# A change to a kernel

A Trainium2 kernel in raw Bass. Each change is traced through the code before it is run; then its result is given, and at the end why.

## The inputs

From the reference program:

~~~python
D_MODEL = 1024
BATCH = 1
SEQ = 512
DEPTH = 2
GRID_W = 64
Q_BLOCK = 128
HEAD_DIM = 64
EPS = 1e-6
A_HEADS = 8
A_KV_HEADS = 2
A_GROUP = A_HEADS // A_KV_HEADS
A_WIDTH = A_HEADS * HEAD_DIM
A_KV_WIDTH = A_KV_HEADS * HEAD_DIM
ROPE_THETA = 10000.0
B_WIDTH = D_MODEL // 2
B_GROUPS = 8
CONV_WIDTH = 31
EVEN_IN = A_WIDTH + 2 * A_KV_WIDTH + 2 * B_WIDTH
EVEN_MIX = A_WIDTH + B_WIDTH
C_HEADS = 8
C_HEAD_DIM = D_MODEL // (2 * C_HEADS)
C_WIDTH = 2 * C_HEADS * C_HEAD_DIM
ODD_IN = 3 * C_WIDTH
REL_BUCKETS = 32
REL_MAX_DIST = 128
MOE_GROUPS = 4
MOE_PER_GROUP = 8
MOE_EXPERTS = MOE_GROUPS * MOE_PER_GROUP
MOE_TOPK = 2
MOE_HIDDEN = 512
MOE_BLOCK = 128
N_EVEN = (DEPTH + 1) // 2
N_ODD = DEPTH // 2
kernel_name = 'hybrid_gqa_conformer_diffattn_hmoe_encoder'
_drawn_inputs = setup_inputs
def setup_inputs(seed: int = 0) -> dict:
    key = jax.random.key(seed)
    ks = jax.random.split(key, 32)
    f32 = jnp.float32
    def nrm(k, shape, scale):
        return jax.random.normal(k, shape, f32) * scale
    def gain(k, shape):
        return 1.0 + 0.02 * jax.random.normal(k, shape, f32)
    D = D_MODEL
    return {
        'x': jax.random.normal(ks[0], (BATCH, SEQ, D), f32),
        'norm_mix': gain(ks[1], (DEPTH, D)),
        'norm_ffn': gain(ks[2], (DEPTH, D)),
        'norm_final': gain(ks[3], (D,)),
        'ev_w_in': nrm(ks[4], (N_EVEN, D, EVEN_IN), D ** -0.5),
        'ev_q_norm': gain(ks[5], (N_EVEN, HEAD_DIM)),
        'ev_k_norm': gain(ks[6], (N_EVEN, HEAD_DIM)),
        'ev_conv_w': nrm(ks[7], (N_EVEN, CONV_WIDTH, B_WIDTH), CONV_WIDTH ** -0.5),
        'ev_conv_b': nrm(ks[8], (N_EVEN, B_WIDTH), 0.02),
        'ev_gn_g': gain(ks[9], (N_EVEN, B_WIDTH)),
        'ev_gn_b': nrm(ks[10], (N_EVEN, B_WIDTH), 0.02),
        'ev_w_out': nrm(ks[11], (N_EVEN, EVEN_MIX, D), EVEN_MIX ** -0.5),
        'od_w_in': nrm(ks[12], (N_ODD, D, ODD_IN), D ** -0.5),
        'od_lam_q1': nrm(ks[13], (N_ODD, C_HEAD_DIM), 0.1),
        'od_lam_k1': nrm(ks[14], (N_ODD, C_HEAD_DIM), 0.1),
        'od_lam_q2': nrm(ks[15], (N_ODD, C_HEAD_DIM), 0.1),
        'od_lam_k2': nrm(ks[16], (N_ODD, C_HEAD_DIM), 0.1),
        'od_subln': gain(ks[17], (N_ODD, 2 * C_HEAD_DIM)),
        'od_w_out': nrm(ks[18], (N_ODD, C_WIDTH, D), C_WIDTH ** -0.5),
        'rel_bias': nrm(ks[19], (REL_BUCKETS, C_HEADS), 0.5),
        'moe_w_group': nrm(ks[20], (DEPTH, D, MOE_GROUPS), D ** -0.5),
        'moe_b_group': nrm(ks[21], (DEPTH, MOE_GROUPS), 0.01),
        'moe_w_expert': nrm(ks[22], (DEPTH, D, MOE_EXPERTS), D ** -0.5),
        'moe_b_expert': nrm(ks[23], (DEPTH, MOE_EXPERTS), 0.01),
        'moe_w1': nrm(ks[24], (DEPTH, MOE_EXPERTS, D, MOE_HIDDEN), D ** -0.5),
        'moe_w3': nrm(ks[25], (DEPTH, MOE_EXPERTS, D, MOE_HIDDEN), D ** -0.5),
        'moe_w2': nrm(ks[26], (DEPTH, MOE_EXPERTS, MOE_HIDDEN, D), MOE_HIDDEN ** -0.5),
    }
def setup_inputs(seed=0):
    import zlib
    import numpy as np
    out = dict(_drawn_inputs(seed))
    spreads = {}
    factors = {'norm_final': 9.07,
     'ev_q_norm': 5.047,
     'ev_k_norm': 4.614,
     'moe_b_group': 15.189,
     'od_subln': 3.725,
     'moe_b_expert': 2.721}
    for name, (base, spread) in spreads.items():
        noise = np.random.default_rng([zlib.crc32(name.encode()), seed]).standard_normal(out[name].shape)
        drawn = base * np.exp(spread * noise) if base else spread * noise
        out[name] = __import__('jax').numpy.asarray(drawn.astype(out[name].dtype))
    for name, factor in factors.items():
        out[name] = (out[name] * factor).astype(out[name].dtype)
    return out
~~~

## The kernel

This version passes the check below. Parts that the changes do not touch are left out, as marked.

~~~python
import math
P = 128
T, D = 512, 1024
TT, KD = T // P, D // P
DEPTH = 2
HD = 64
A_HEADS, A_KV = 8, 2
A_HEADS_PER_KV = A_HEADS // A_KV
CONV_W = 31
C_HEADS = 8
NG, NPG, NE = 4, 8, 32
FH = 512
FK = FH // P
HH = FH // 2
SLOT = 64
NBLK = NE + 2 * T // SLOT
RING = 3
LAM_INIT = 0.8 - 0.6 * math.exp(-0.3 * 1)
NB_L0, NB_L1 = 6, 8
REL = 1024
RB_W = T + 3 * P
# ... lines 22 to 28 stand in the diff
C_W = _at
P_COLS = {}
_at = 0
# ... lines 32 to 37 left out
def build(nc, x, consts, params, bucket, norm_final, ev_w_in, ev_w_out, od_w_in, od_w_out, w1, w3, w2, out):
# ... lines 39 to 42 left out
    I32, U32 = mybir.dt.int32, mybir.dt.uint32
    ALU, ACT, AX = mybir.AluOpType, mybir.ActivationFunctionType, mybir.AxisListType.X
    ctx = ExitStack()
    with ctx:
        base = (nc.sbuf_base + 127) // 128 * 128
        size_of = {F32: 4, F32R: 4, BF16: 2, I32: 4, U32: 4}
        class Region:
            def __init__(self, at, size):
                self.at, self.end = at, at + size
            def take(self, name, shape, dt=F32):
                n = size_of[dt]
                for s in shape[1:]:
                    n *= s
                n = (n + 31) // 32 * 32
                t = nc.alloc_sbuf_tensor_at(name, shape, dt, offset=self.at)
                self.at += n
                assert self.at <= self.end, name
                return t
        KB = 1024
# ... lines 62 to 66 left out
        ring_at = rows_at + 16 * KB
        tail_at = ring_at + 144 * KB
        tail_size = nc.sbuf_usable_end - tail_at
        X = keep.take("X", [P, TT, D])
        CT = keep.take("CT", [P, C_W])
# ... lines 72 to 75 left out
        def cst(name):
            a, w = C_COLS[name]
            return CT[:, a:a + w]
# ... lines 79 to 82 left out
        HN = rows.take("HN", [P, TT, D])
        PT = Region(rows_at, 16 * KB).take("PT", [P, 2, TT, T])
# ... lines 85 to 87 left out
        xg = xg2[0:SLOT, :]
        xT = mw.take("xT", [P, KD, SLOT])
        hh2 = mw.take("hh2", [P, FH])
        hh = hh2[0:SLOT, :]
        sgate = mw.take("sgate", [P, FH])
        hT = mw.take("hT", [P, FK, SLOT])
        ysb = mw.take("ysb", [P, 512])
        ring = Region(ring_at, 144 * KB)
        W13, W2 = [], []
        for s in range(RING):
# ... lines 98 to 104 stand in the diff
        raw0 = m0.take("raw0", [P, 2, 4, 512])
        whi0, wlo0 = m0.take("whi0", [P, 4, 512], F32R), m0.take("wlo0", [P, 4, 512], F32R)
        zqk = m0.take("zqk", [P, TT, 640])
# ... lines 108 to 111 left out
        ctmp = Region(ring_at + 96 * KB, 8 * KB).take("ctmp", [P, 4, T])
        qT0 = m0.take("qT0", [P, 4, T])
        zeros = m0.take("zeros", [P, T])
# ... lines 115 to 126 left out
        tl = Region(tail_at, tail_size)
        bkt = tl.take("bkt", [32, REL])
        line = tl.take("line", [8, REL])
        tl = Region(tail_at, tail_size)
        P0 = tl.take("P0", [P, 3, T])
        tl = Region(tail_at, tail_size)
        Am = tl.take("Am", [P, 2, T])
        osq = tl.take("osq", [P, T])
        msum = tl.take("msum", [P, 2, T])
# ... lines 136 to 141 stand in the diff
        ssum = sm.take("ssum", [P, 64])
        rsum = sm.take("rsum", [P, 64])
        ssq = sm.take("ssq", [P, 40])
        gc = sm.take("gc", [P, 2, TT, HD])
        gs = sm.take("gs", [P, 2, TT, HD])
        sm = Region(small_at, 8 * KB)
# ... lines 148 to 151 left out
        gi = sm.take("gi", [P, TT, 8], U32)
        em = sm.take("em", [P, TT, 8])
        ei = sm.take("ei", [P, TT, 8], U32)
        r4 = sm.take("r4", [P, 12, TT])
        ohg = sm.take("ohg", [P, TT, NG])
        elw = sm.take("elw", [P, TT, NG, NPG])
        elg = sm.take("elg", [P, TT, NPG])
# ... lines 159 to 182 stand in the diff
        s_const, s_bkt, s_gfin = sem("s_const"), sem("s_bkt"), sem("s_gfin")
        s_x = [sem(f"s_x_{t}") for t in range(TT)]
        s_line_mm, s_line, s_line_st = sem("s_line_mm"), sem("s_line"), sem("s_line_st")
        s_lam = sem("s_lam")
        s_sq, s_rstd, s_hn, s_htps, s_hi, s_lo = (sem(n) for n in ("s_sq", "s_rstd", "s_hn", "s_htps", "s_hi", "s_lo"))
        s_raw = [sem("s_raw0"), sem("s_raw1")]
        s_uhi, s_ulo, s_used = sem("s_uhi"), sem("s_ulo"), sem("s_used")
        s_gdone = sem("s_gdone")
        s_gfree = [sem("s_gfree0"), sem("s_gfree1")]
        s_tab, s_tab2, s_zero0, s_conv, s_convd = sem("s_tab"), sem("s_tab2"), sem("s_zero0"), sem("s_conv"), sem("s_convd")
        s_kvT, s_kvtr = sem("s_kvT"), sem("s_kvtr")
        s_cprod, s_cadd, s_convp = sem("s_cprod"), sem("s_cadd"), sem("s_convp")
        s_zsq, s_zss, s_zrs, s_zn, s_r2, s_rope = (sem(n) for n in ("s_zsq", "s_zss", "s_zrs", "s_zn", "s_r2", "s_rope"))
        s_qktr, s_qk = sem("s_qktr"), sem("s_qk")
        s_gmean, s_gcen, s_gsq, s_gvar, s_grs, s_gnr, s_gy = (sem(n) for n in ("s_gmean", "s_gcen", "s_gsq", "s_gvar", "s_grs", "s_gnr", "s_gy"))
        s_s = [sem("s_s0"), sem("s_s1")]
        s_mx = [sem("s_mx0"), sem("s_mx1")]
        s_nmx = [sem("s_nmx0"), sem("s_nmx1")]
        s_exp = [sem("s_exp0"), sem("s_exp1")]
        s_rs = [sem("s_rs0"), sem("s_rs1")]
        s_pn = [sem("s_pn0"), sem("s_pn1")]
        s_tr = [sem("s_tr0"), sem("s_tr1")]
        s_pt = [sem("s_pt0"), sem("s_pt1")]
        s_o = [sem("s_o0"), sem("s_o1")]
        s_cathi = [sem("s_cathi0"), sem("s_cathi1")]
        s_cat = [sem("s_cat0"), sem("s_cat1")]
        s_ps2, s_kz, s_kzz, s_wb = sem("s_ps2"), sem("s_kz"), sem("s_kzz"), [sem("s_wb0"), sem("s_wb1")]
        s_osb, s_osq, s_ms, s_ors, s_on = (sem(n) for n in ("s_osb", "s_osq", "s_ms", "s_ors", "s_on"))
        s_hfa, s_hfd = sem("s_hfa"), sem("s_hfd")
        s_oln, s_orms = sem("s_oln"), sem("s_orms")
        s_mix = [sem("s_mix0"), sem("s_mix1")]
        def sems2(name):
            return [sem(f"{name}_{l}") for l in range(DEPTH)]
        s_hnst, s_lgps, s_lgT, s_lgtr, s_rt, s_M, s_gexp, s_rank, s_cnt, s_nb, s_bst, s_sel, s_idx, s_tabs = (
            sem(n) for n in ("s_hnst", "s_lgps", "s_lgT", "s_lgtr", "s_rt", "s_M", "s_gexp", "s_rank", "s_cnt", "s_nb", "s_bst",
                             "s_sel", "s_idx", "s_tabs"))
        s_w13 = [[sem(f"s_w13_{l}_{s}") for s in range(RING)] for l in range(DEPTH)]
        s_w2 = [[sem(f"s_w2_{l}_{s}") for s in range(RING)] for l in range(DEPTH)]
# ... lines 221 to 229 stand in the diff
        groups = [(ev_in, 0, 512), (ev_in, 512, 256), (ev_in, 1280, 512), (ev_in, 768, 512),
                  (ev_out, 0, 512), (ev_out, 512, 512),
                  (od_in, 0, 512), (od_in, 512, 512), (od_in, 1024, 512), (od_in, 1536, 512),
                  (od_in, 2048, 512), (od_in, 2560, 512), (od_out, 0, 512), (od_out, 512, 512)]
        FEATURE_MAJOR = {1, 2, 3, 6, 7, 8, 9}
        def stage(G):
            return (raw0, whi0, wlo0) if G < NB_L0 else (raw1, whi1, wlo1)
# ... lines 237 to 246 left out
        def split_hi(act, G, k):
# ... lines 248 to 257 left out
            act.activation(whi[:, u % 4, 0:w], raw[:, c % 2, k % 4, 0:w], ACT.Copy).then_inc(s_uhi, 1)
        def split_lo(dve, G, k):
# ... lines 260 to 263 left out
            dve.tensor_tensor(wlo[:, u % 4, 0:w], raw[:, c % 2, k % 4, 0:w],
                              whi[:, u % 4, 0:w].bitcast(F32), ALU.subtract).then_inc(s_ulo, 1)
        def dense(pe, G, hi, lo, after=None, chunk=None):
# ... lines 267 to 271 left out
            for k in range(KD):
# ... lines 273 to 276 left out
                for a in range(n_banks):
                    b = B[4 * (G % 2) + a][:, :]
                    t = slice(a * P, a * P + P)
                    for n, (wp, xp) in enumerate(((whi, hi), (wlo, hi), (whi, lo))):
# ... lines 281 to 284 left out
                        last = pe.matmul(b, lhsT, rhs, start=(k == 0 and n == 0), stop=(k == KD - 1 and n == 2))
                    if k == KD - 1:
                        last.then_inc(s_gdone, 4 // n_banks)
                if k < KD - 1:
                    last.then_inc(s_used, 1)
# ... lines 290 to 294 left out
        def bcast(ap, n):
            return ap.unsqueeze(2).broadcast_to([ap.shape[0], ap.shape[1], n])
# ... lines 297 to 305 left out
        def _(sp):
            for t in range(TT):
                sp.dma_start(X[:, t, :], x[0, t * P:t * P + P, :]).then_inc(s_x[t], 16)
            sp.dma_start(CT[:, :], consts).then_inc(s_const, 16)
# ... lines 310 to 313 left out
            def load_w13(l, s, e):
                src = slice(e, e + 1) if isinstance(e, int) else bass.ds(e, 1)
                for j, w in enumerate((w1, w3)):
                    sp.dma_start(W13[s][:, j, :, :], w[l, src].rearrange("e (k p) f -> p (e k) f", p=P)
                                 ).then_inc(s_w13[l][s], 16)
            def load_w2(l, s, e):
# ... lines 320 to 325 stand in the diff
                        load_group(sp, G)
                        if G == 2:
                            sp.wait_ge(s_line, 2)
                            sp.dma_start(line_dram, line[:, :]).then_inc(s_line_st, 16)
                        if G == 3:
                            load_w13(0, 0, 0)
                else:
                    tot = sp.snap(sp.value_load(blkI[0:1, NE:NE + 1], min_val=NE, max_val=NBLK))
# ... lines 334 to 339 stand in the diff
                            for h in range(2):
                                load_bias(sp, h)
                    for h in range(2, C_HEADS):
                        sp.wait_ge(s_mx[1], 8 * (h - 1))
                        load_bias(sp, h)
                    load_group(sp, NB_L0 + NB_L1 - 1)
# ... lines 346 to 351 stand in the diff
                load_w13(l, 2, 2)
                sp.wait_ge(s_gdone, 4 * (NB_L0 if l == 0 else NB_L0 + NB_L1))
                if l == 1:
# ... lines 355 to 360 stand in the diff
                sp.wait_ge(s_lgps, l + 1)
                sp.wait_ge(s_xg[l], 16)
                load_w2(l, 2, 2)
                sp.wait_ge(s_bst, 2 * l + 2)
                def refill(s, e):
                    done = sp.snap(sp.value_load(blkI[0:1, slice(e - 2, e - 1) if isinstance(e, int) else bass.ds(e - 2, 1)],
                                                 min_val=1, max_val=NBLK))
# ... lines 368 to 371 left out
                with sp.Fori(1, NE // RING) as i:
                    for s in range(RING):
                        refill(s, sp.snap(i * RING + s))
                for e in range(NE // RING * RING, NE):
# ... lines 376 to 381 stand in the diff
        def _(pe):
            ident = cst("ident")
            pe.wait_ge(s_const, 32)
            def transposes(i, after=None):
                for k in range(KD):
                    for t in range(TT):
                        if k == 0:
                            pe.wait_ge(s_hn, TT * i + t + 1)
                        last = pe.transpose(B[k][:, t * P:t * P + P], HN[:, t, k * P:k * P + P], ident)
                    last.then_inc(s_htps, 1)
                    if after and k in after:
                        after[k]()
            def mixer0():
# ... lines 395 to 400 left out
                def kv_transposes():
                    pe.wait_ge(s_line, 2)
                    for j in range(2):
                        pe.wait_ge(s_kvT, j + 1)
                        for t in range(TT):
                            last = pe.transpose(B[6 + j][:, t * P:t * P + P], kvT[:, j, t * P:t * P + P], ident)
                        last.then_inc(s_kvtr, 1)
# ... lines 408 to 412 left out
                for j in range(5):
                    for t in range(TT):
                        last = pe.transpose(B[j][:, t * P:t * P + P], zqk[:, t, j * P:j * P + P], ident)
                    last.then_inc(s_qktr, 1)
                pe.wait_ge(s_qk, 8)
                N = A_HEADS * TT
                for n in range(N + 4):
# ... lines 420 to 426 left out
                    if 0 <= m < N:
# ... lines 428 to 430 left out
                        for kt in range(TT):
                            last = pe.transpose(B[2 + m % 2][:, kt * P:kt * P + P], P0[:, m % 3, kt * P:kt * P + P], ident)
                        last.then_inc(s_tr[0], 1)
                    if n >= 4 and (n - 4) % 8 == 7:
# ... lines 435 to 439 left out
                        for kt in range(TT):
                            for o in range(2):
                                last = pe.matmul(B[4 + j % 2][o * HD:o * HD + HD, :], v0[:, kt, kv * HD:kv * HD + HD],
# ... lines 443 to 462 left out
            def mixer1():
# ... lines 464 to 469 left out
                def head_output(h, kts):
                    for kt in kts:
# ... lines 472 to 475 left out
                        last = pe.matmul(B[6][:, :], v1[:, kt, h * P:h * P + P], PT[:, h % 2, kt, :],
# ... lines 477 to 485 left out
                for n in range(N + 4):
# ... lines 487 to 496 left out
                    if 0 <= m < N:
# ... lines 498 to 500 left out
                        for kt in range(TT):
                            last = pe.transpose(B[4 + m % 2][:, kt * P:kt * P + P], Am[:, m % 2, kt * P:kt * P + P], ident)
                        last.then_inc(s_tr[1], 1)
# ... lines 504 to 511 left out
            def router(l):
# ... lines 513 to 520 left out
                for t in range(TT):
                    last = pe.transpose(B[1][:, t * 64:t * 64 + NG + NE], logT[:, t * P:t * P + P], ident[0:NG + NE, 0:NG + NE])
                last.then_inc(s_lgtr, 1)
                pe.wait_ge(s_M, l + 1)
                pe.wait_ge(s_cbf, 3)
                for t in range(TT):
                    for u in range(t + 1):
                        last = pe.matmul(B[2][:, t * NE:t * NE + NE], cbf[:, 0 if u == t else 1, :], Mb[:, u, :],
                                         start=u == 0, stop=u == t)
                last.then_inc(s_rank, 1)
                for t in range(TT):
                    last = pe.matmul(B[3][0:NE, 0:1], Mb[:, t, :], cbf[:, 1, 0:1], start=t == 0, stop=t == TT - 1)
                last.then_inc(s_cnt, 1)
                pe.wait_ge(s_nb, l + 1)
# ... lines 535 to 542 stand in the diff
                    pe.transpose(B[0][:, 0:P], xg2[:, 0:P], ident)
                    for k in range(1, KD):
                        last = pe.transpose(B[0][:, k * SLOT:k * SLOT + SLOT], xg[:, k * P:k * P + P], ident[0:SLOT, 0:SLOT])
                    return last
                def hidden_transposes(c):
                    bank = B[(2, 5)[c]]
                    pe.transpose(bank[:, 0:P], hh2[:, 2 * c * P:2 * c * P + P], ident)
                    return pe.transpose(bank[:, SLOT:2 * SLOT], hh[:, (2 * c + 1) * P:(2 * c + 2) * P], ident[0:SLOT, 0:SLOT])
                def expert(e, s, use):
                    at = (lambda v: slice(v, v + 1)) if isinstance(e, int) else (lambda v: bass.ds(v, 1))
                    b0 = pe.snap(pe.value_load(blkI[0:1, at(e)], min_val=0, max_val=NBLK))
                    b1 = pe.snap(pe.value_load(blkI[0:1, at(e + 1)], min_val=1, max_val=NBLK))
                    with pe.Fori(b0, b1) as b:
                        pe.wait_ge(s_w13[l][s], 32 * use)
                        pe.wait_ge(s_xT[l], b + 2)
                        for c in range(2):
                            for k in range(KD):
                                for j in range(2):
                                    last = pe.matmul(B[(1, 4)[c]][j * SLOT:j * SLOT + SLOT, 0:HH], xT[:, k, :],
                                                     W13[s][:, j, k, c * HH:c * HH + HH], start=k == 0, stop=k == KD - 1)
                            last.then_inc(s_g1[l], 1)
                        for c in range(2):
                            pe.wait_ge(s_h[l], 2 * b + c + 1)
                            hidden_transposes(c).then_inc(s_htr[l], 1)
                            if c == 0:
# ... lines 568 to 570 left out
                                pe.wait_ge(s_yev[l], b + 1)
                            pe.wait_ge(s_hT[l], 2 * b + c + 1)
                            for k in range(2 * c, 2 * c + 2):
                                for j in range(2):
                                    last = pe.matmul(B[3][j * SLOT:j * SLOT + SLOT, :], hT[:, k, :], W2[s][:, k, j * 512:j * 512 + 512],
                                                     start=k == 0, stop=k == FK - 1)
                        last.then_inc(s_g2[l], 1)
# ... lines 578 to 590 left out
        def _(act):
            def rms(i, ready):
                if i:
                    act.activation(tabw[:, 0:1], cst("eps6"), ACT.Ln)
                for t in range(TT):
                    act.wait_ge(*ready(t))
                    act.activation(HN[:, t, :], X[:, t, :], ACT.Square, accum_out=stats[:, t:t + 1]).then_inc(s_sq, 1)
                if i == 0:
                    act.wait_ge(s_const, 32)
                act.wait_ge(s_sq, (TT + 1) * i + TT)
                act.activation(stats[:, 4:8], stats[:, 0:4], ACT.Ln, scale=1.0 / D, bias=cst("eps6")).then_inc(s_sq, 1)
                act.wait_ge(s_sq, (TT + 1) * (i + 1))
                act.activation(stats[:, 8:12], stats[:, 4:8], ACT.Exp, scale=-0.5).then_inc(s_rstd, 1)
# ... lines 604 to 619 left out
            def mixer0():
# ... lines 621 to 658 left out
                for n in range(N + 3):
# ... lines 660 to 668 left out
                    if m >= 0:
# ... lines 670 to 673 left out
                        act.activation(PT[:, h % 2, :, qt * P:qt * P + P], B[2 + m % 2][:, :].rearrange("p (k q) -> p k q", k=TT),
                                       ACT.Copy).then_inc(s_pt[0], 1)
                        if m % 8 == 0 and m > 0 or m == N - 1:
                            j = (m - 1) // 8
                            act.wait_ge(s_o[0], j + 1)
                            act.activation(hi0[:, j, :], B[4 + j % 2][:, :], ACT.Copy).then_inc(s_cathi[0], 1)
                splits(4, ks=range(4))
                for c in range(4):
# ... lines 682 to 686 left out
                    act.activation(hpad[:, c, 0:T], B[7][:, :], ACT.Ln, bias=cst("eps5")).then_inc(s_grs, 1)
                for c in range(4):
                    act.wait_ge(s_grs, c + 1)
                    act.activation(hpad[:, c, 0:T], hpad[:, c, 0:T], ACT.Exp, scale=-0.5).then_inc(s_gnr, 1)
                for c in range(4):
                    act.wait_ge(s_gnr, 4 + c + 1)
                    act.activation(hpad[:, c, 0:T], sg0[:, c, :], ACT.Silu, scale=par("gng")[:, c:c + 1],
                                   bias=par("gnb")[:, c:c + 1]).then_inc(s_gy, 1)
                    act.wait_ge(s_gy, c + 1)
                    act.activation(hi0[:, 4 + c, :], hpad[:, c, 0:T], ACT.Copy).then_inc(s_cathi[0], 1)
# ... lines 697 to 703 stand in the diff
                    if G == 7:
                        def mid():
                            evacuate(6, lambda a, b: act.activation(qT1[:, a, :], b[:, :], ACT.Copy, scale=HD ** -0.5))
                    elif G == 9:
                        def mid():
                            evacuate(8, lambda a, b: act.activation(kT1[:, a, :], b[:, :], ACT.Copy))
                    elif G == 11:
                        def mid():
                            evacuate(10, lambda a, b: act.activation(v1[:, a, 0:512], b[:, :], ACT.Copy))
# ... lines 713 to 716 left out
                for n in range(N + 12):
                    if n >= 11 and n % TT == 3 and n < N + 8:
# ... lines 719 to 722 left out
                        act.activation(osb[:, h % 3, :], B[6][:, :], ACT.Copy).then_inc(s_osb, 1)
# ... lines 724 to 729 left out
                    if 0 <= m < N:
# ... lines 731 to 734 left out
                        act.activation(PT[:, h % 2, :, qt * P:qt * P + P], B[4 + m % 2][:, :].rearrange("p (k q) -> p k q", k=TT),
                                       ACT.Copy).then_inc(s_pt[1], 1)
# ... lines 737 to 744 left out
                    if n >= 13 and n % TT == 1:
# ... lines 746 to 749 left out
                        act.activation(msum[:, h % 2, :], B[7][:, :], ACT.Copy).then_inc(s_ors, 1)
                        if h % 2:
                            act.wait_ge(s_ors, h + 1)
                            act.activation(msum[:, :, :], msum[:, :, :], ACT.Ln, bias=cst("eps5")).then_inc(s_oln, 1)
                            act.wait_ge(s_oln, h // 2 + 1)
                            act.activation(msum[:, :, :], msum[:, :, :], ACT.Exp, scale=-0.5).then_inc(s_orms, 1)
                    if n >= 19 and n % (2 * TT) == 3:
                        for h in range((n - 19) // TT, (n - 19) // TT + 2):
                            act.wait_ge(s_on, h + 1)
                            act.activation(hi1[:, h, :], osb[:, h % 3, :], ACT.Copy, scale=lamt[:, 7:8]).then_inc(s_cathi[1], 1)
                splits(12, ks=range(4, KD))
                splits(13)
            def router(l):
# ... lines 763 to 768 stand in the diff
                act.wait_ge(s_lgps, l + 1)
                act.activation(logT[:, :], B[0][0:NG + NE, :], ACT.Copy).then_inc(s_lgT, 1)
                act.wait_ge(s_rt, 2 * l + 1)
                act.activation(r4[:, 8:12, :].rearrange("p a b -> p (a b)"), g8[:, :, 0:4], ACT.Exp).then_inc(s_gexp, 1)
                act.wait_ge(s_rt, 2 * l + 2)
                act.activation(r4[:, 5, :], r4[:, 4, :], ACT.Exp).then_inc(s_gexp, 1)
            def experts(l):
# ... lines 776 to 783 stand in the diff
                        act.activation(sgate[SLOT:P, c * HH:c * HH + HH], B[(1, 4)[c]][0:SLOT, 0:HH], ACT.Silu).then_inc(s_sg[l], 1)
                    for c in range(2):
                        act.wait_ge(s_htr[l], 2 * b + c + 1)
# ... lines 787 to 803 stand in the diff
        @block.vector
        def _(dve):
            dve.wait_ge(s_const, 32)
            lp = par("lam").rearrange("p (j d) -> p j d", j=4)
            for j in range(2):
                dve.tensor_tensor_reduce(out=(ssum, rsum)[j][:, :], in0=lp[:, 2 * j, :], in1=lp[:, 2 * j + 1, :], scale=1.0, scalar=0.0,
                                         op0=ALU.mult, op1=ALU.add, accum_out=lamt[:, j:j + 1]).then_inc(s_lam, 1)
            for j, name in enumerate(("tri", "ones", "triexp")):
                w = C_COLS[name][1]
                dve.tensor_copy(cbf[:, j, 0:w], cst(name)).then_inc(s_cbf, 1)
            def normalise(i):
                dve.wait_ge(s_rstd, i + 1)
                for t in range(TT):
                    dve.tensor_scalar(HN[:, t, :], X[:, t, :], stats[:, 8 + t:9 + t], None, ALU.mult).then_inc(s_hn, 1)
            def mixer_input(i, l, hi, lo):
                for k in range(KD):
                    dve.wait_ge(s_hi, KD * (i // 2) + k + 1)
                    dve.scalar_tensor_tensor(out=lo[:, k, :], in0=B[k][:, :], scalar=par("nmix")[:, l * KD + k:l * KD + k + 1],
                                             in1=hi[:, k, :].bitcast(F32), op0=ALU.mult, op1=ALU.subtract).then_inc(s_lo, 1)
# ... lines 823 to 840 left out
            def mixer0():
# ... lines 842 to 851 left out
                def conv(n):
                    for _ in range(n):
# ... lines 854 to 863 left out
                        else:
                            ins = dve.scalar_tensor_tensor(out=sg0[:, c, :], in0=hpad[:, c, w:w + T], scalar=conv_w[:, c, w:w + 1],
# ... lines 866 to 933 left out
            def mixer1():
# ... lines 935 to 970 left out
                for n in range(N):
# ... lines 972 to 974 left out
                    for m in range(2):
# ... lines 976 to 980 left out
                        dve.tensor_tensor_reduce(out=Pm[:, n % 2, m, :], in0=B[2 * m + n % 2][:, :], in1=Wb[:, h % 2, o:stop:-1],
                                                 scale=1.0, scalar=-3.0e38, op0=ALU.add, op1=ALU.max,
                                                 accum_out=mx[:, 2 * n + m:2 * n + m + 1]).then_inc(s_mx[1], 1)
                    dve.wait_ge(s_mx[1], 2 * n + 2)
                    dve.tensor_scalar(nmx[:, 2 * n:2 * n + 2], mx[:, 2 * n:2 * n + 2], -1.0, None, ALU.mult).then_inc(s_nmx[1], 1)
# ... lines 986 to 996 left out
                add_residual(1, 1)
            def router(l):
# ... lines 999 to 1004 stand in the diff
                                      ).then_inc(s_hfd, 1)
                step = [0]
                s_v = s_mv[l]
                def count(ins):
                    step[0] += 1
                    ins.then_inc(s_v, 1)
                def link(ins):
                    step[0] += 1
                    ins.then_inc(s_v, 1)
                    dve.wait_ge(s_v, step[0])
# ... lines 1015 to 1040 left out
                dve.tensor_tensor(r4[:, 4, :], em[:, :, 1], em[:, :, 0], ALU.subtract).then_inc(s_rt, 1)
# ... lines 1042 to 1046 left out
                dve.tensor_tensor(Mb[:, :, :], OH[:, :, 0, :], OH[:, :, 1, :], ALU.add).then_inc(s_M, 1)
# ... lines 1048 to 1062 left out
                link(dve.tensor_tensor(nbk[:, 1:8], nbk[:, 0:1].broadcast_to([NE, 7]), cst("thr")[0:NE, :], ALU.is_gt))
                link(dve.tensor_reduce(nbk[:, 8:9], nbk[:, 1:8], AX, ALU.add))
                link(dve.tensor_scalar(nbk[:, 9:10], nbk[:, 8:9], 1.0, None, ALU.add))
                dve.tensor_copy(nbb[:, :], nbk[:, 9:10].broadcast_to([NE, P])).then_inc(s_nb, 1)
# ... lines 1067 to 1070 left out
                link(dve.tensor_tensor(thrm[:, :, :], bcast(rk[:, 0, :], 7), cst("thr").unsqueeze(1).broadcast_to([P, 8, 7]), ALU.is_ge))
                link(dve.tensor_reduce(rk[:, 1, :], thrm[:, :, :], AX, ALU.add))
                bs = blkf[:, 0:NE].unsqueeze(1).broadcast_to([P, 8, NE])
                link(dve.tensor_tensor(pk[:, :, :, :].rearrange("p t j e -> p (t j) e"), OH[:, :, :, :].rearrange("p t j e -> p (t j) e"), bs, ALU.mult))
                link(dve.tensor_reduce(rk[:, 2, :], pk[:, :, :, :].rearrange("p t j e -> p (t j) e"), AX, ALU.add))
# ... lines 1076 to 1098 stand in the diff
                def rows():
                    dve.tensor_tensor(xT[:, :, :], B[0][:, :].rearrange("p (k s) -> p k s", k=KD), gain, ALU.mult).then_inc(s_xT[l], 1)
                dve.wait_ge(s_xtr[l], 1)
                rows()
                with dve.Fori(0, tot) as b:
                    for c in range(2):
                        dve.wait_ge(s_sg[l], 2 * b + c + 1)
                        dve.tensor_tensor(hh[:, c * HH:c * HH + HH], B[(1, 4)[c]][SLOT:P, 0:HH], sgate[SLOT:P, c * HH:c * HH + HH], ALU.mult
# ... lines 1107 to 1125 stand in the diff
                dve.scalar_tensor_tensor(out=HN[:, t, :], in0=X[:, t, :], scalar=stats[:, 8 + t:9 + t], in1=gfin[:, :],
                                         op0=ALU.mult, op1=ALU.mult).then_inc(s_hn, 1)
        @block.gpsimd
        def _(pool):
            pool.memset(kz0[:, :, :, :], 0.0).then_inc(s_zero0, 1)
            pool.memset(hpad[:, :, :], 0.0).then_inc(s_zero0, 1)
            pool.memset(zeros[:, :], 0.0).then_inc(s_zero0, 1)
            pool.wait_ge(s_const, 32)
            for j, g in enumerate(("qn", "kn")):
                pool.tensor_tensor(gc[:, j, :, :], cst("ropec").rearrange("p (t d) -> p t d", t=TT),
                                   par(g).unsqueeze(1).broadcast_to([P, TT, HD]), ALU.mult).then_inc(s_tab, 1)
# ... lines 1137 to 1139 left out
                for o in range(2):
                    pool.tensor_tensor(ov[:, :, :, o, :], sv[:, :, :, o, :], gv[:, :, 1 - o, :].unsqueeze(1).broadcast_to([P, TT, 2, 16]),
                                       ALU.mult).then_inc(s_tab2, 1)
            pool.wait_ge(s_zn, 1)
            pool.wait_ge(s_tab2, 4)
            for t in range(TT):
                for j, (a, n) in enumerate(((0, A_HEADS), (A_HEADS, A_KV))):
# ... lines 1147 to 1149 left out
                    for o in range(2):
                        last = pool.tensor_tensor(dst[:, :, :, o, :], src[:, :, :, 1 - o, :],
                                                  tab[:, :, o, :].unsqueeze(1).broadcast_to([P, n, 2, 16]), ALU.mult)
# ... lines 1153 to 1160 stand in the diff
                    continue
                pool.wait_ge(s_cprod, i + 1)
                if w >= 2:
                    pool.wait_ge(s_cadd, i - 2 * n_first + 1)
                last = w == CONV_W - 1
# ... lines 1166 to 1190 stand in the diff
            pool.wait_ge(s_gfree[0], 4 * 4)
            pool.wait_ge(s_gfree[1], 4 * 4)
# ... lines 1193 to 1199 left out
def shape_constants():
    import numpy as np
    c = np.zeros((P, C_W), np.float32)
    def put(name, value):
        a, w = C_COLS[name]
        c[:, a:a + w] = value
    p = np.arange(P)
    put("ident", np.eye(P))
    put("blk64", (p[:, None] // 64 == p[None, :] // 64) / 64.0)
    put("mean128", 1.0 / P)
    put("tri", p[:, None] < p[None, :])
    put("ones", 1.0)
# ... lines 1212 to 1218 stand in the diff
    inv = 10000.0 ** (-np.arange(16) / 16.0)
    ang = np.concatenate([np.tile((tok // 64)[:, None] * inv, 2), np.tile((tok % 64)[:, None] * inv, 2)], axis=1)
    sign = np.tile(np.repeat([-1.0, 1.0], 16), 2)
    put("ropec", np.cos(ang).reshape(TT, P, HD).transpose(1, 0, 2).reshape(P, -1))
    put("ropes", (np.sin(ang) * sign).reshape(TT, P, HD).transpose(1, 0, 2).reshape(P, -1))
    rel = np.arange(REL) - (T - 1)
    n = np.abs(rel)
    f = np.float32
    large = 8 + (np.log(np.maximum(n, 1).astype(f) / f(8)) / f(math.log(128 / 8)) * f(8)).astype(np.int32)
# ... lines 1228 to 1230 left out
def pack_params(d):
    import numpy as np
    pr = np.zeros((P, P_W), np.float32)
    def put(name, value, rows=P):
        a, w = P_COLS[name]
        pr[:rows, a:a + w] = value
# ... lines 1237 to 1267 left out
~~~

## The check

Each version is built for the chip and then run in the instruction-level simulator with its race detector on. The run must end, and the outputs must be finite and agree with the reference within bounds. A version can fail by a data race, a semaphore race, a deadlock, NaN or inf, wrong values, a read of memory that it has not written, or a refusal by the build. The simulator fills memory that was never written with NaN and refuses most reads of bytes that still belong to an earlier tile.

## Change 1, to the kernel above

~~~diff
--- before.py
+++ after.py
@@ -22,7 +22,7 @@
 C_COLS = {}
 _at = 0
 for _n, _w in (("ident", P), ("blk64", P), ("mean128", P), ("tri", P), ("ones", P), ("triexp", NE + 1),
-               ("thr", 7), ("iota", SLOT), ("tok", TT), ("eps6", 1), ("eps5", 1),
+               ("thr", 7), ("iota", SLOT), ("tok", TT), ("gcol", 1), ("jcol", 1), ("eps6", 1), ("eps5", 1),
                ("ropec", TT * HD), ("ropes", TT * HD)):
     C_COLS[_n] = (_at, _w)
     _at += _w
@@ -98,7 +98,6 @@
             W13.append(ring.take(f"w13_{s}", [P, 2, KD, FH]))
             W2.append(ring.take(f"w2_{s}", [P, FK, D]))
         hTf = Region(ring_at + 128 * KB, 16 * KB).take("hTf", [P, KD, T])
-        YG = Region(ring_at + 96 * KB, 32 * KB).take("YG", [P, 2 * TT, D])
         gfin = Region(ring_at, 4 * KB).take("gfin", [P, D])
         m0 = Region(ring_at + 32 * KB, 112 * KB)
         hi0, lo0 = m0.take("hi0", [P, KD, T], F32R), m0.take("lo0", [P, KD, T], F32R)
@@ -136,6 +135,8 @@
         tl = Region(tail_at, tail_size)
         slotsel = tl.take("slotsel", [P, 8, SLOT])
         blksel = tl.take("blksel", [P, 8, NBLK + 1])
+        blkt = tl.take("blkt", [P, 8, NBLK + 1])
+        blkg = tl.take("blkg", [P, 8, NBLK + 1])
         sm = Region(small_at, 8 * KB)
         mx = sm.take("mx", [P, 64])
         nmx = sm.take("nmx", [P, 64])
@@ -159,24 +160,26 @@
         eid = sm.take("eid", [P, TT, 2])
         OH = sm.take("OH", [P, TT, 2, NE])
         Mb = sm.take("Mb", [P, TT, NE], BF16)
-        sm2 = Region(tail_at + 4 * KB, tail_size - 4 * KB)
+        sm2 = Region(tail_at + 8 * KB, tail_size - 8 * KB)
         pk = sm2.take("pk", [P, TT, 2, NE])
         keep2 = Region(keep.at, keep.end - keep.at)
         cbf = keep2.take("cbf", [P, 3, P], BF16)
         rk = keep2.take("rk", [P, 6, 8])
         wgt = keep2.take("wgt", [P, TT, 2])
-        sloti = keep2.take("sloti", [P, 8], U32)
         idxI = keep2.take("idxI", [SLOT, NBLK + 1], U32)
         icol = keep2.take("icol", [SLOT, 1], U32)
-        passed = keep2.take("passed", [P, 1])
+        rowf = keep2.take("rowf", [P, NBLK + 1])
+        rowI = keep2.take("rowI", [P, NBLK + 1], U32)
+        gate = keep2.take("gate", [P, NBLK + 1])
+        rcol = keep2.take("rcol", [P, 1], U32)
         blkf = keep2.take("blkf", [P, NE + 1])
         blkI = keep2.take("blkI", [1, NE + 1], I32)
         nbk = keep2.take("nbk", [NE, 16])
         nbb = keep2.take("nbb", [NE, P], BF16)
         thrm = keep2.take("thrm", [P, 8, 7])
         B = [ctx.enter_context(nc.psum_tensor(f"bank{i}", [P, 512], F32)) for i in range(8)]
-        hn_dram = [nc.dram_tensor(f"hn_dram{l}", (T, D), F32, kind="Internal").ap() for l in range(DEPTH)]
-        y_dram = [nc.dram_tensor(f"y_dram{l}", (NBLK * SLOT, D), F32, kind="Internal").ap() for l in range(DEPTH)]
+        hn_dram = [nc.dram_tensor(f"hn_dram{l}", (T + SLOT, D), F32, kind="Internal").ap() for l in range(DEPTH)]
+        x_dram = [nc.dram_tensor(f"x_dram{l}", (2 * (T + SLOT), D // 2), F32, kind="Internal").ap() for l in range(DEPTH)]
         line_dram = nc.dram_tensor("line_dram", (8, REL), F32, kind="Internal").ap()
         def sem(name):
             return ctx.enter_context(nc.semaphore(name))
@@ -221,9 +224,7 @@
         s_icol, s_xg, s_xtr, s_xT, s_g1, s_sg, s_h, s_htr, s_hT, s_g2, s_yev, s_yst = (
             sems2(n) for n in ("s_icol", "s_xg", "s_xtr", "s_xT", "s_g1", "s_sg", "s_h", "s_htr", "s_hT", "s_g2", "s_yev", "s_yst"))
         s_mv = sems2("s_mv")
-        s_yg = [sem(f"s_yg_{j}") for j in range(2 * TT)]
-        s_all = sem("s_all")
-        s_mo = sems2("s_mo")
+        s_rcol, s_gsel, s_gidx, s_row, s_xst = sems2("s_rcol"), sem("s_gsel"), sem("s_gidx"), sem("s_row"), sem("s_xst")
         s_out, s_cbf, s_y0 = sem("s_out"), sem("s_cbf"), sem("s_y0")
         ev_in, ev_out = ev_w_in[0], ev_w_out[0]
         od_in, od_out = od_w_in[0], od_w_out[0]
@@ -320,6 +321,11 @@
                 src = slice(e, e + 1) if isinstance(e, int) else bass.ds(e, 1)
                 sp.dma_start(W2[s][:, :, :], w2[l, src].rearrange("e (k p) d -> p (e k) d", p=P)
                              ).then_inc(s_w2[l][s], 16)
+            def reload_x(l, tot):
+                sp.wait_ge(s_yst[l], 16 * tot + 16)
+                for t in range(TT):
+                    sp.dma_start(X[:, t, :], x_dram[l][2 * t * P:2 * (t + 1) * P, :].rearrange("(p j) n -> p (j n)", j=2)
+                                 ).then_inc(s_x[t], 16)
             for l in range(DEPTH):
                 if l == 0:
                     for G in (2, 3, 4, 5):
@@ -334,6 +340,8 @@
                     sp.wait_ge(s_g2[0], tot)
                     for G in range(NB_L0, NB_L0 + NB_L1 - 1):
                         load_group(sp, G)
+                        if G == NB_L0:
+                            reload_x(0, tot)
                         if G == NB_L0 + 1:
                             sp.wait_ge(s_rstd, 3)
                             sp.wait_ge(s_line_st, 16)
@@ -346,6 +354,8 @@
                 if l == 0:
                     sp.wait_ge(s_cat[0], 8)
                     sp.wait_ge(s_y0, 32)
+                    for q in range(DEPTH):
+                        sp.wait_ge(s_yst[q], 16)
                 else:
                     sp.wait_ge(s_o[1], C_HEADS)
                     load_w2(1, 1, 1)
@@ -355,6 +365,8 @@
                     load_w13(1, 0, 0)
                 load_w2(l, 0, 0)
                 load_w13(l, 1, 1)
+                sp.wait_ge(s_mix[l], 2 * TT)
+                sp.dma_start(x_dram[l][0:2 * T, :].rearrange("(t p j) n -> p t (j n)", p=P, j=2), X[:, :, :]).then_inc(s_xst, 16)
                 sp.wait_ge(s_hnst, 16 * l + 16)
                 if l == 0:
                     load_w2(0, 1, 1)
@@ -376,6 +388,7 @@
                     refill(e % RING, e)
             tot = sp.snap(sp.value_load(blkI[0:1, NE:NE + 1], min_val=NE, max_val=NBLK))
             sp.wait_ge(s_g2[1], tot)
+            reload_x(1, tot)
             sp.dma_start(gfin[:, :], norm_final.rearrange("(a d) -> a d", a=1).broadcast_to([P, D])).then_inc(s_gfin, 16)
             sp.wait_ge(s_out, 16 * TT)
         @block.tensor
@@ -535,8 +548,15 @@
                 pe.matmul(B[4][:, 0:NE + 1], nbb[:, :], cbf[0:NE, 2, 0:NE + 1], start=True, stop=True).then_inc(s_cnt, 1)
                 pe.wait_ge(s_sel, l + 1)
                 for j in range(8):
-                    last = pe.matmul(B[5][0:SLOT, 0:NBLK + 1], slotsel[:, j, :], blksel[:, j, :], start=j == 0, stop=j == 7)
+                    last = pe.matmul(B[5][0:SLOT, 0:NBLK + 1], slotsel[:, j, :], blkt[:, j, :], start=j == 0, stop=j == 7)
                 last.then_inc(s_idx, 1)
+                pe.wait_ge(s_gsel, l + 1)
+                for j in range(8):
+                    pe.matmul(B[6][0:SLOT, 0:NBLK + 1], slotsel[:, j, :], blkg[:, j, :], start=j == 0, stop=j == 7)
+                    pe.matmul(B[6][SLOT:P, 0:NBLK + 1], slotsel[:, j, :], blkg[:, j, :], start=j == 0, stop=j == 7)
+                for j in range(8):
+                    last = pe.matmul(B[7][SLOT:P, 0:NBLK + 1], slotsel[:, j, :], blkt[:, j, :], start=j == 0, stop=j == 7)
+                last.then_inc(s_gidx, 1)
             def experts(l):
                 pe.wait_ge(s_tabs, l + 1)
                 def row_transposes():
@@ -697,7 +717,7 @@
                 splits(4, ks=range(4, KD))
                 splits(5)
             def mixer1():
-                rms(2, lambda t: (s_mo[0], 2 * (t + 1)))
+                rms(2, lambda t: (s_x[t], 32))
                 mixer_input(2, 1, hi1)
                 splits(6)
                 for G in range(7, 12):
@@ -763,6 +783,8 @@
                 i = 2 * l + 1
                 rms(i, lambda t: (s_mix[l], t + 1 + TT))
                 act.wait_ge(s_y0, 32)
+                for q in range(DEPTH):
+                    act.wait_ge(s_yst[q], 16)
                 for k in range(1, KD, 2):
                     act.wait_ge(s_htps, KD * i + k + 1)
                     act.activation(hTf[:, k, :], B[k][:, :], ACT.Copy, scale=par("nffn")[:, l * KD + k:l * KD + k + 1]).then_inc(s_hfa, 1)
@@ -776,8 +798,7 @@
                 act.wait_ge(s_bst, 2 * l + 2)
                 tot = act.snap(act.value_load(blkI[0:1, NE:NE + 1], min_val=NE, max_val=NBLK))
                 act.activation(r4[:, 11, :], r4[:, 4, :], ACT.Copy).then_inc(s_yev[l], 1)
-                act.activation(r4[:, 10, :], r4[:, 4, :], ACT.Copy).then_inc(s_yst[l], 1)
-                y = y_dram[l].rearrange("(b s) d -> b s d", s=SLOT)
+                act.wait_ge(s_row, l + 1)
                 with act.Fori(0, tot) as b:
                     for c in range(2):
                         act.wait_ge(s_g1[l], 2 * b + c + 1)
@@ -787,17 +808,13 @@
                         act.activation(hT[:, 2 * c:2 * c + 2, :].rearrange("p k s -> p (k s)"), B[(2, 5)[c]][:, 0:2 * SLOT], ACT.Copy
                                        ).then_inc(s_hT[l], 1)
                     act.wait_ge(s_g2[l], b + 1)
-                    act.wait_ge(s_yst[l], 32 * b + 1)
-                    act.activation(ysb[:, :], B[3][:, :], ACT.Copy).then_inc(s_yev[l], 1)
-                    act.wait_ge(s_yev[l], b + 2)
-                    for j in range(2):
-                        act.dma_start(y[bass.ds(b, 1), :, j * 512:j * 512 + 512].rearrange("b s n -> (b s) n"),
-                                      ysb[j * SLOT:j * SLOT + SLOT, :]).then_inc(s_yst[l], 16)
+                    act.wait_ge(s_yst[l], 16 * b + 16)
+                    act.activation(ysb[:, :], B[3][:, :], ACT.Copy, scale=gate[:, bass.ds(b, 1)]).then_inc(s_yev[l], 1)
             for l in range(DEPTH):
                 (mixer0, mixer1)[l]()
                 router(l)
                 experts(l)
-            rms(4, lambda t: (s_mo[1], 2 * (t + 1)))
+            rms(4, lambda t: (s_x[t], 48))
             for t in range(TT):
                 act.wait_ge(s_hn, 4 * TT + t + 1)
                 act.dma_start(out[0, t * P:t * P + P, :], HN[:, t, :]).then_inc(s_out, 16)
@@ -999,6 +1016,8 @@
                 i = 2 * l + 1
                 normalise(i)
                 dve.wait_ge(s_y0, 32)
+                for q in range(DEPTH):
+                    dve.wait_ge(s_yst[q], 16)
                 for k in range(0, KD, 2):
                     dve.wait_ge(s_htps, KD * i + k + 1)
                     dve.tensor_scalar(hTf[:, k, :], B[k][:, :], par("nffn")[:, l * KD + k:l * KD + k + 1], None, ALU.mult
@@ -1076,23 +1095,25 @@
                 link(dve.tensor_tensor(rk[:, 3, :], rk[:, 2, :], rk[:, 1, :], ALU.add))
                 link(dve.scalar_tensor_tensor(out=rk[:, 4, :], in0=rk[:, 1, :], scalar=-float(SLOT), in1=rk[:, 0, :],
                                               op0=ALU.mult, op1=ALU.add))
-                link(dve.scalar_tensor_tensor(out=rk[:, 5, :], in0=rk[:, 3, :], scalar=float(SLOT), in1=rk[:, 4, :],
-                                              op0=ALU.mult, op1=ALU.add))
-                link(dve.tensor_copy(sloti[:, :], rk[:, 5, :]))
+                link(dve.tensor_tensor(rk[:, 5, :].rearrange("p (t j) -> p t j", j=2), bcast(cst("tok"), 2),
+                                       rk[:, 4, :].rearrange("p (t j) -> p t j", j=2), ALU.subtract))
                 dve.tensor_tensor(slotsel[:, :, :], it.unsqueeze(1).broadcast_to([P, 8, SLOT]), bcast(rk[:, 4, :], SLOT), ALU.is_equal)
                 link(dve.tensor_tensor(blksel[:, :, :], it[:, 0:NBLK + 1].unsqueeze(1).broadcast_to([P, 8, NBLK + 1]), bcast(rk[:, 3, :], NBLK + 1), ALU.is_equal))
-                for t in range(TT):
-                    last = dve.tensor_scalar(blksel[:, 2 * t:2 * t + 2, :], blksel[:, 2 * t:2 * t + 2, :], cst("tok")[:, t:t + 1], None, ALU.mult)
-                    if t < TT - 1:
-                        count(last)
-                last.then_inc(s_sel, 1)
+                dve.tensor_tensor(blkt[:, :, :], blksel[:, :, :], bcast(rk[:, 5, :], NBLK + 1), ALU.mult).then_inc(s_sel, 1)
                 dve.wait_ge(s_idx, l + 1)
-                dve.tensor_copy(idxI[:, :], B[5][0:SLOT, 0:NBLK + 1]).then_inc(s_tabs, 1)
+                dve.tensor_scalar(idxI[:, :], B[5][0:SLOT, 0:NBLK + 1], cst("gcol")[0:SLOT, :], None, ALU.add).then_inc(s_tabs, 1)
+                dve.tensor_tensor(blkg[:, :, :], blksel[:, :, :], bcast(wgt[:, :, :].rearrange("p t j -> p (t j)"), NBLK + 1), ALU.mult
+                                  ).then_inc(s_gsel, 1)
                 dve.wait_ge(s_hnst, 16 * l + 16)
                 link(dve.memset(xg2[SLOT:P, 0:P], 0.0))
                 link(dve.memset(hh2[SLOT:P, 0:P], 0.0))
                 link(dve.memset(hh2[SLOT:P, 2 * P:3 * P], 0.0))
                 dve.memset(r4[:, 3, :], 0.0).then_inc(s_xT[l], 1)
+                dve.wait_ge(s_gidx, l + 1)
+                dve.tensor_copy(gate[:, :], B[6][:, 0:NBLK + 1])
+                link(dve.tensor_scalar(rowf[0:SLOT, :], B[5][0:SLOT, 0:NBLK + 1], 2.0, None, ALU.mult))
+                link(dve.tensor_scalar(rowf[SLOT:P, :], B[7][SLOT:P, 0:NBLK + 1], 2.0, None, ALU.mult))
+                dve.tensor_tensor(rowI[:, :], rowf[:, :], cst("jcol").broadcast_to([P, NBLK + 1]), ALU.add).then_inc(s_row, 1)
             def experts(l):
                 tot = dve.snap(dve.value_load(blkI[0:1, NE:NE + 1], min_val=NE, max_val=NBLK))
                 gain = bcast(par("nffn")[:, l * KD:l * KD + KD], SLOT)
@@ -1107,19 +1128,10 @@
                                           ).then_inc(s_h[l], 1)
                     dve.wait_ge(s_xtr[l], b + 2)
                     rows()
-            def combine(l):
-                for t in range(TT):
-                    for j in range(2):
-                        dve.wait_ge(s_yg[2 * t + j], 16 * (l + 1))
-                        if j:
-                            dve.wait_ge(s_mo[l], 2 * t + 1)
-                        dve.scalar_tensor_tensor(out=X[:, t, :], in0=YG[:, 2 * t + j, :], scalar=wgt[:, t, j:j + 1], in1=X[:, t, :],
-                                                 op0=ALU.mult, op1=ALU.add).then_inc(s_mo[l], 1)
             for l in range(DEPTH):
                 (mixer0, mixer1)[l]()
                 router(l)
                 experts(l)
-                combine(l)
             dve.wait_ge(s_rstd, 5)
             dve.wait_ge(s_gfin, 16)
             for t in range(TT):
@@ -1153,8 +1165,8 @@
             last.then_inc(s_r2, 1)
             pool.wait_ge(s_zero0, 3)
             for l in range(DEPTH):
-                pool.dma_start(y_dram[l][NE * SLOT:NBLK * SLOT, :].rearrange("(p a) (h n) -> p (a h) n", p=P, n=T),
-                               zeros[:, :].unsqueeze(1).broadcast_to([P, (NBLK - NE) * SLOT // P * D // T, T])).then_inc(s_y0, 16)
+                pool.dma_start(hn_dram[l][T:T + SLOT, :].rearrange("s (h n) -> (s h) n", h=2), zeros[:, :]).then_inc(s_y0, 16)
+                pool.dma_start(x_dram[l][2 * T:2 * (T + SLOT), :], zeros[:, :]).then_inc(s_yst[l], 16)
             for i, (w, c) in enumerate(pool_taps):
                 n_first = 4 - DVE_CHUNKS
                 if w == 0:
@@ -1166,25 +1178,29 @@
                 pool.tensor_tensor(sg0[:, c, :], sg0[:, c, :], ctmp[:, i % 4, :], ALU.add).then_inc(s_convp if last else s_cadd, 1)
             def experts(l):
                 pool.wait_ge(s_hn, (2 * l + 2) * TT)
-                pool.dma_start(hn_dram[l].rearrange("(t p) d -> p t d", p=P), HN[:, :, :]).then_inc(s_hnst, 16)
+                pool.dma_start(hn_dram[l][0:T, :].rearrange("(t p) d -> p t d", p=P), HN[:, :, :]).then_inc(s_hnst, 16)
                 pool.wait_ge(s_tabs, l + 1)
                 tot = pool.snap(pool.value_load(blkI[0:1, NE:NE + 1], min_val=NE, max_val=NBLK))
                 pool.wait_ge(s_hnst, 16 * l + 16)
-                more = pool.snap(tot + 1)
-                with pool.Fori(0, more) as b:
+                def gather(b):
                     pool.wait_ge(s_xT[l], b + 1)
-                    pool.tensor_copy(icol[:, :], idxI[:, bass.ds(b, 1)]).then_inc(s_icol[l], 1)
+                    pool.tensor_copy(icol[:, :], idxI[:, bass.ds(b, 1)] if not isinstance(b, int) else idxI[:, b:b + 1]).then_inc(s_icol[l], 1)
                     pool.wait_ge(s_hnst, 16 * l + 16)
                     pool.wait_ge(s_icol[l], b + 1)
                     pool.indirect_dma_start(out=xg2[0:SLOT, :], out_offset=None, in_=hn_dram[l],
                                             in_offset=bass.IndirectOffsetOnAxis(ap=icol[:, :], axis=0)).then_inc(s_xg[l], 16)
-                pool.wait_ge(s_yst[l], 32 * tot + 1)
-                pool.tensor_tensor(passed[:, :], CT[:, 0:1], CT[:, 0:1], ALU.mult).then_inc(s_all, 1)
-                pool.wait_ge(s_all, l + 1)
-                pool.wait_ge(s_y0, 32)
-                for j in range(2 * TT):
-                    pool.indirect_dma_start(out=YG[:, j, :], out_offset=None, in_=y_dram[l],
-                                            in_offset=bass.IndirectOffsetOnAxis(ap=sloti[:, j:j + 1], axis=0)).then_inc(s_yg[j], 16)
+                gather(0)
+                pool.wait_ge(s_row, l + 1)
+                pool.wait_ge(s_xst, 16 * l + 16)
+                with pool.Fori(0, tot) as b:
+                    gather(pool.snap(b + 1))
+                    pool.wait_ge(s_yst[l], 16 * b + 16)
+                    pool.tensor_copy(rcol[:, :], rowI[:, bass.ds(b, 1)]).then_inc(s_rcol[l], 1)
+                    pool.wait_ge(s_xst, 16 * l + 16)
+                    pool.wait_ge(s_rcol[l], b + 1)
+                    pool.wait_ge(s_yev[l], b + 2)
+                    pool.indirect_dma_start(out=x_dram[l], out_offset=bass.IndirectOffsetOnAxis(ap=rcol[:, :], axis=0),
+                                            in_=ysb[:, :], in_offset=None, compute_op=ALU.add).then_inc(s_yst[l], 16)
             experts(0)
             pool.wait_ge(s_rstd, 3)
             pool.memset(kz1[:, :, :, :], 0.0).then_inc(s_kzz, 1)
@@ -1212,7 +1228,9 @@
     put("triexp", p[:, None] < np.arange(NE + 1)[None, :])
     put("thr", SLOT * (1.0 + np.arange(7)))
     put("iota", np.arange(SLOT))
-    put("tok", p[:, None] + P * np.arange(TT)[None, :])
+    put("tok", p[:, None] + P * np.arange(TT)[None, :] - T)
+    put("gcol", (T + p % SLOT)[:, None])
+    put("jcol", (2 * (T + p % SLOT) + p // SLOT)[:, None])
     put("eps6", 1e-6)
     put("eps5", 1e-5)
     tok = np.arange(T)
~~~

### Trace

1. The diff, in order.
 - C_COLS gains `gcol` and `jcol`; `tok` becomes token minus T.
 - YG goes; blkt and blkg arrive at the tail, and pk moves to tail + 8 KB.
 - keep2 loses sloti and passed, and gains rowf, rowI, gate, rcol.
 - hn_dram grows to T+SLOT rows; x_dram replaces y_dram, with 2·(T+SLOT) rows of 512.
 - Semaphores: s_yg, s_all, s_mo go; s_rcol, s_gsel, s_gidx, s_row, s_xst arrive.
 - SP: reload_x, waits on s_yst, and a store of X.
 - PE: new matmuls into B[6], B[7]. ACT: ysb scaled by gate.
 - DVE: rowf, rowI, gate, blkt, blkg. Pool: padding writes, gathers one ahead, accumulate scatter.

2. Index arithmetic. NBLK = 32 + 1024/64 = 48. A used slot sums (tok − T) over the one matching pair, so B[5] holds token − 512, and an empty slot 0. idxI adds gcol = 512 + p: used slots give the token only if gcol is T. Can that be right? With `put("gcol", (T + p % SLOT))`, a used slot gives token − 512 + 512 + p%64 = token + p, unless rk5 removes p. `rk[:, 5]` is tok − rk4, and rk4 is rank − 64·(rank // 64), the slot inside the block, which equals output partition p. So used gives token − T − slot + T + slot = token; empty gives 512 + slot, a padding row. Rows 512 to 575 lie inside hn_dram.

3. Row indices: 2·(token − T − s) + 2·(T + s) + j = 2·token + j. Partitions 64 to 127 have j = 1 and s = p − 64. x_dram viewed as 1152 rows of 512 matches `(t p j) n`. Empty slots hit 1024 + 2s + j, up to 1151. Within one scatter every index is unique: a block is one expert, a token picks two distinct experts, and padding rows differ per partition. The Trainium skill's DMA page warns about duplicates in one scatter; none occur.

4. Column 48 of blksel: no pair is in block 48, so idxI column 48 is padding and the last gather at b + 1 = tot ≤ 48 is in range. rowI is read up to tot − 1.

5. PE operand exactness. slotsel is 0/1 and blkt an integer of magnitude up to 575, in F32. The earlier code multiplied token numbers in the same form. B[6][0:64], B[6][64:128] and B[7][64:128] are start/stop groups over different quadrants, so the interleaving of the two B[6] groups cannot clear one another: the PSUM page makes zero regions bank × quadrant. B[7][64:128] is allowed as the M=64 column tile at partition 64, a form expert matmuls already use in j = 1.

6. Who uses B[6], B[7] before? Router transposes write B[0..7]; hTf evacuations read B[6] on DVE and B[7] on ACT, counted in s_hfd and s_hfa. The router's logits matmul reads all hTf chunks (its waits are in left-out lines), and lgps precedes. The new matmuls come long after s_lgps on PE, so those evacuations are behind it. After: the next layer's dense G=6 writes B[0..3] and G=7 writes B[4..7], after transposes(2) writes B[0..7]. Those wait s_hn for `TT*2 + t + 1`, which follows on DVE in program order after the gate copies; completion of DVE reads of B[6] is shown by normalise waiting on s_rstd, which rests on s_x reload, on scatters, on row. The chain is complete.
 B[5] is read again by rowf after s_gidx while experts write hidden transposes into B[5] for c = 1. PE's hidden_transposes(1) waits s_h, a DVE multiply issued after rowI. rowf is linked, and s_row is waited by ACT before its loop, so s_sg follows. It closes. B[4]: ones matmul `B[4][:, 0:33]` is read for blkf before s_bst; unchanged. But does PE start in B[4] or B[1] while DVE reads B[5]? Different banks.

7. DVE copies `gate` without inc or link, then rowf twice, then rowI increments s_row. ACT reads gate after s_row ≥ l+1. Does an increment on rowI cover gate? link waits for the first rowf's completion, on an engine that the PSUM page calls strict FIFO, with completions in order; the kernel's slotsel, also unlinked before blksel's link and read by PE through s_sel, relies on the same. link waits on s_v as exact step counts; step counts shift consistently: removed count calls for t < 3 go with their increments.

8. blkt is unlinked with s_sel; PE reads slotsel through it. blksel read by blkg afterwards was linked. blkg's overwriting in layer 1: earlier PE reads are behind s_gidx.

9. Tail space: slotsel 8·64·4 = 2048 B; blksel, blkt, blkg 8·49·4 = 1568 B each, sum 6752 B < 8192. pk at 8 KB takes 4·2·32·4 = 1024 B, ending at 9216. Am and osq and msum in the tail take 4096 + 2048 + 4096 = 10240 B, so the tail holds it. keep2: added rowf, rowI, gate 3·224 (196 rounded to 32) = 672, rcol 32; removed sloti 32, passed 32: net 640 B. Contents: cbf 768, rk 192, wgt 32, idxI 224, icol 32, blkf 160, blkI 160, nbk 64, nbb 256, thrm 224, plus 704 = 2816 B. The size of keep is in left-out lines, and CT grows by 8 B. The total cannot be formed.

10. s_yst counting. Pool's padding write gives 16 per layer; scatter b waits 16b+16 and increments 16, so final 16·tot+16. All increments on one semaphore from Pool DMAs in sequence: scatter 0 waits 16, which SP, ACT and DVE also wait at ≥16. For layer 0, those waits precede scatters: is s_yst[0] ≥16 observable as a race with scatter 0? Scatter 0 waits for s_yst at 16 itself, so the threshold is met only by the padding. For s_yst[1] in layer 0 the same. In router(1) the waits for s_yst[0] ≥ 16 are long satisfied.

11. ysb: ACT waits s_yst ≥ 16b+16 (scatter b−1 finished reading) before writing, then s_yev b+2; scatter waits s_yev b+2. The first s_yev comes from the r4 copy. PE waits s_yev b+1 before writing B[3]. Does the r4[:, 11] copy still order? Unchanged.

12. Gather ahead: gather(b+1) waits s_xT ≥ b+2, i.e. xT from gather b is done, so xg2 is free. s_xT b+2 for trip 0 comes from rows() before the loop, which needs s_xtr 1, needing s_xg 16 from gather(0). PE uses xT, waits b+2, and within the trip does row_transposes of the next after s_xg 16(b+2). Then DVE `rows()` overwrites xT after s_xtr b+2. Pool trip b: gather(b+1) does not depend on scatter b. Scatter b needs s_yev b+2, from PE's g2 of b. No cycle. icol: rewritten in gather(b+1) after s_xT b+2, behind gather b. rcol: rewritten after s_yst 16b+16, behind scatter b−1.

13. DVE before s_row: gather(0) needs s_xT ≥ 1, given before s_gidx. PE's router waits s_gsel then increments s_gidx; `dve.wait_ge(s_hnst)` needs Pool's store. PE waits s_tabs later. No cycle.

14. The X store: SP waits s_mix[l] ≥ 8, the mixer residual's count per TT×2, matching rms's `t + 1 + TT`. X is then read by HN normalise and by this DMA, both reads. x_dram row writes by scatter wait s_xst. Position on SP queue: after load_w13(l,1,1), before s_hnst; no cycle since s_mix depends on groups loaded earlier, unless G 4, 5 or 12, 13 are loaded later; for l=1 group 13 is loaded before this block at `load_group(sp, NB_L0 + NB_L1 - 1)`, and SP already waits s_gdone for all groups.

15. Reload: reload_x(0) waits s_yst[0] ≥ 16tot+16, so all accumulates have landed. It writes X; earlier readers of X are the SP store (s_xst, behind scatters), rms(1) Square on ACT and normalise on DVE (behind s_hn). s_x targets 32 and 48 match 16+16+16. One DMA per s_x[t] in flight at a time. DVE reads X in normalise(2) after s_rstd 3, behind ACT's waits. The residual in mixer 1 likewise. reload sits after load_group(6): does it block? load_group(6)'s own waits might involve s_used of earlier use, satisfied. Group 6 has 8 k-steps in two raw chunks, and load_group(6) loads through raw rings: if its second half waits on splits of the first, that is ACT split_hi(6), issued after rms(2) which waits s_x ≥ 32 from reload_x, which SP issues only after load_group(6).

16. Is that a cycle? raw1 likely holds `[P, 2, 4, 512]` as raw0, indexed `c % 2, k % 4`: two chunks of 4, so all 8 k of G=6 fit without recycling within the group. Its slots are free because layer 0's groups are over (s_g2[0] passed). load_group(7) then needs splits(6), issued later than reload. The order closes as far as the printed indices show.

17. Layer 1's raw1 and whi1 regions against YG's removal: the old combine kept YG at ring + 96 KB; the removed s_mo waits ordered rms(2). Buffers of mixer 1 overlay weight rings, guarded by s_g2[0] ≥ tot. gfin at ring_at is W13[0]: after s_g2[1] ≥ tot, unchanged. ysb, at mw, is read by the last scatter; is mw overlaid with rows or mixer 1 buffers? mixer 1's writes to rows follow s_x ≥ 32, hence reload, hence s_yst. `pool.memset(kz1)` comes after s_rstd 3.
 HN rows: rms(2) writes HN after s_x 32; the hn_dram store read HN and is behind s_hnst. xg2 and mw possibly share rows: the last row_transposes of gather tot must finish before load_group(6)... raw1 is in the ring, HN in rows. The last gather b+1=tot writes xg2 possibly over HN? It precedes scatter tot−1 in Pool issue, not in completion, but DVE's final rows() waits s_xtr, and ACT's rms(2) writes HN without waiting for it.

18. Does something order that? scatter tot−1 waits s_yev tot+1, after g2 of tot−1; PE's lines for c == 0 (left out) hold the row transposes before g2, with the s_xg wait. Since `last.then_inc(s_g2)` comes after them on the in-order PE queue, the final gather and its transposes precede the last scatter and the reload. The old form had the same position in the trip. DVE's final rows() reads B[0] and writes xT; normalise(2) comes later on DVE, and transposes(2) on PE wait s_hn, behind it. If xT overlays HN chunks, ACT's Square against rows() is the question: old rms waited s_mo, a DVE increment issued after rows(); the new wait, s_x, comes by Pool scatter and SP, neither of which waits DVE's last s_xT (value tot+2).

19. Following it. DVE in its last trip: h for c=0 and 1, `dve.wait_ge(s_xtr[l], b + 2)`, rows() writes xT with s_xT → tot+2. Pool's last gather waits s_xT ≥ tot+1 only. PE waits b+2 = tot+1 in its last trip. So rows() of b = tot−1 reaches nobody before reload. mw buffers xT, xg2 sit after `HN = rows.take`, and `PT = Region(rows_at, 16 * KB)`: rows spans 16 KB, ring_at = rows_at + 16 KB, and mw is declared between them with xT 8·64·4 = 2 KB, in left-out lines 85 to 87. HN takes TT·D·4 = 16 KB, all of rows, so mw either aliases rows or sits elsewhere; the DVE wait on s_hnst before `memset(xg2[SLOT:P, 0:P])` suggests that xg2 aliases HN. xg2 4 KB, xT 2, hh2 2, sgate 2, hT 1, ysb 2 KB = 13 KB, within 16 KB. xT then lies at bytes 4096 to 6143, HN tile t=1.

20. So ACT's Square on t=1 writes HN[:, 1, :] after s_x[1] ≥ 32, while DVE's last rows() writes the same bytes with no path to ACT in order. Does another ACT wait cover it? s_htr, s_g2 precede; none names s_xT; PE's later waits come after ACT. In time the scatter and reload take microseconds, so values survive, but a detector judging by semaphores sees two unordered writes. Layer 1 with rms(4) is the same.

21. Forecast: indices, banks and counts close; the removed s_mo wait was what carried DVE's last xT write to ACT's rms, and the new chain SP–Pool–PE–ACT does not. The aliasing is inferred from the DVE wait on s_hnst, as its line is left out. A data race on HN/xT is the likeliest failure.

Verdict before the run: it fails with a data race (chance of passing: 35 in 100).

### Result

The version failed with a data race.

~~~text
RaceCondition: Single-core race (core 0)
WRITE(HN_55) without proper synchronization with prior op WRITE(xT_59) which is DVE instruction #482, but this WRITE is only synchronized with DVE instructions through #481.
Prior Instruction I-6148 : DVE TensorTensor wait:S[s_xtr_0]>=R[DVE_tmp_6145] out=[dt.float32@xT_59_set:[[512, 128], [1, 512]]] in=[dt.float32@bank0_set:[[512, 128], [1, 512]], dt.float32@PR_51_set+16:[[1209, 128], [1, 8], [0, 64]]] op=AluOpType.mult  update:S[s_xT_0]++1
Current Instruction I-4786 : ACT Activation wait:S[s_x_1]>=32 out=[dt.float32@HN_55_set+1024:[[4096, 128], [1, 1024]], dt.float32@stats_52_set+1:[[16, 128], [1, 1]]] in=[dt.float32@X_49_set+1024:[[4096, 128], [1, 1024]], 0, 1, 0] func=ActivationFunctionType.Square  update:S[s_sq]++1
~~~

## Why change 1 failed

Another version passed the same check. Against the failing version:

~~~diff
--- before.py
+++ after.py
@@ -810,6 +810,7 @@
                     act.wait_ge(s_g2[l], b + 1)
                     act.wait_ge(s_yst[l], 16 * b + 16)
                     act.activation(ysb[:, :], B[3][:, :], ACT.Copy, scale=gate[:, bass.ds(b, 1)]).then_inc(s_yev[l], 1)
+                act.wait_ge(s_xT[l], act.snap(tot + 2))
             for l in range(DEPTH):
                 (mixer0, mixer1)[l]()
                 router(l)
~~~

The message names two writes to shared bytes. `rows()` writes `xT` after `s_xtr_0`, and ACT's `Square` for t=1 writes `HN` after `s_x[1]` reaches 32. Its `HN_55_set+1024` is byte 4096 per partition, where a 4 KB `xg2` would put `xT`; the aliasing line is left out, but the pair confirms the overlap.

The last trip's `rows()` raises `s_xT[0]` to tot + 2: 1 from the memset, 1 before the loop, tot inside. Within the layer, PE and `gather` wait for at most tot + 1. The new chain of ysb, scatter, `reload_x` and `s_x` never takes in that increment. The old `rms(2)` waited for `s_mo[0]`, raised by DVE in `combine`, which stood after `rows()`; the change removed it.

The rule, from the message, is that a write must be synchronised with the prior write by another engine. The repair, `act.wait_ge(s_xT[l], act.snap(tot + 2))`, waits for exactly that increment in each layer, a real ordering.

By the code a chip's values would likely survive either order, so only the checker objects. The final `xT` is read by nobody, `Square` leaves only scratch in `HN` (its `accum_out` is what is used), and `normalise` rewrites every `HN` tile later on DVE. Not run on a chip.

The trace in hindsight. The forecast was right, and steps 18 to 20 decided it: the `s_mo` wait gone, `s_xT` at tot + 2 unseen by others, and tile t=1 picked from the byte offset.

Step 7 is false: "strict FIFO, with completions in order" is credited to the PSUM page for DVE; that page calls the VectorE queue strict FIFO, but states in-order completion for MATMULs.
Step 2's "B[5] holds token − 512" is false: it holds token − 512 − slot, as the same step later finds.
Step 5's "over different quadrants" is false for `B[6][SLOT:P]` and `B[7][SLOT:P]`: those share quadrants and are kept apart by their banks; the two B[6] groups differ in quadrants.
Step 6's "ones matmul" is false for `B[4][:, 0:NE + 1]`: its moving operand is `cbf[0:NE, 2, 0:NE + 1]`, which is `triexp`. Neither slip touches the verdict.
Step 20's "so values survive" rests on microseconds; the code's reason is that both written values are dead.

Step 19 guessed the aliasing from left-out lines, and the message settles it. Steps 16 and 18 also leaned on left-out lines. The passing run raised no objection to steps 7 and 16.

To carry over. When a change removes a consumer whose semaphore also told another engine that a loop was over, check that the new wait chain includes the last trip's extra write, here a prefetch into a buffer that shares bytes with the next phase's scratch.
